# A change to a kernel

A Trainium2 kernel in raw Bass. Each change is traced through the code before it is run; then its result is given, and at the end why.

## The inputs

From the reference program:

~~~python
D_MODEL = 2048
BATCH = 1
SEQ = 256
DEPTH = 1
MIX_WIDTH = D_MODEL
HEAD_DIM = 128
ATTN_WIDTH = MIX_WIDTH // 2
ATTN_HEADS = ATTN_WIDTH // HEAD_DIM
POOL_WIDTH = MIX_WIDTH - ATTN_WIDTH
POOL_WINDOWS = (2, 4, 8, 16)
POOL_GROUPS = len(POOL_WINDOWS)
POOL_GROUP_WIDTH = POOL_WIDTH // POOL_GROUPS
IN_WIDTH = 3 * ATTN_WIDTH + POOL_WIDTH
MOBA_BLOCK = 256
MOBA_TOPK = 3
Q_CHUNK = 64
REL_BUCKETS = 32
REL_MAX_DIST = 1024
D_FF = 256 * ((8 * D_MODEL // 3 + 255) // 256)
CONV_WIDTH = 3
EPS = 1e-6
NEG = -1e30
DEPTH_2 = 2
N_META = 16
GRID_W = 64
EPS_2 = 1e-5
N_EVEN = (DEPTH_2 + 1) // 2
N_ODD = DEPTH_2 // 2
SSD_HEAD_DIM = 64
SSD_WIDTH = D_MODEL
SSD_HEADS = SSD_WIDTH // SSD_HEAD_DIM
SSD_GROUPS = 8
SSD_STATE = 128
SSD_GN = SSD_GROUPS * SSD_STATE
SSD_CONV = 5
SSD_CONV_CH = SSD_WIDTH + 2 * SSD_GN
CHUNK = 128
CONV_WIDTH_2 = D_MODEL
CONV_KERNEL = 31
IN_E = sum(IN_E_SIZES)
OUT_E = SSD_WIDTH + CONV_WIDTH_2
NA_HEAD_DIM = 64
NA_WIDTH = D_MODEL
NA_KH = 8
NA_KW = 16
def setup_inputs(seed=0):
    out = dict(first_inputs(seed))
    for name, value in second_inputs(seed + 1).items():
        if name != "x":
            out[name + "_2"] = value
    return out
def setup_inputs(seed=0):
    import zlib
    import numpy as np
    out = dict(_drawn_inputs(seed))
    spreads = {}
    factors = {'attn_norm_g': 3.832,
     'q_norm_g': 8.0,
     'k_norm_g': 8.0,
     'ffn_norm_g': 3.633,
     'conv_b': 7.642,
     'e_norm_g_2': 3.909,
     'e_conv_b_2': 3.938,
     'e_ssd_norm_g_2': 6.029,
     'e_dw_b_2': 8.0,
     'e_ln_g_2': 8.0,
     'e_ln_b_2': 8.0,
     'o_norm_g_2': 8.0,
     'o_rpb_2': 8.0,
     'final_norm_g_2': 22.183,
     'e_D_2': 64.0}
    for name, (base, spread) in spreads.items():
        noise = np.random.default_rng([zlib.crc32(name.encode()), seed]).standard_normal(out[name].shape)
        drawn = base * np.exp(spread * noise) if base else spread * noise
        out[name] = __import__('jax').numpy.asarray(drawn.astype(out[name].dtype))
    for name, factor in factors.items():
        out[name] = (out[name] * factor).astype(out[name].dtype)
    return out
~~~

## The kernel

This version passes the check below. Parts that the changes do not touch are left out, as marked.

~~~python
from contextlib import ExitStack
import concourse.bass as bass
import numpy as np
from concourse import mybir
P = 128
D = 2048
KT = D // P
META = 16
SEQ = 256
TOK = META + SEQ
HEADS = 8
FF = 5632
FT = FF // P
RING = 4
CW = 8 * P
LEAD = 3
# ... lines 17 to 19 left out
TAPS = 31
# ... lines 21 to 27 left out
ADD, SUB, MUL, MAX = ALU.add, ALU.subtract, ALU.mult, ALU.max
# ... lines 29 to 50 left out
DW = (432, 656)
YSEGS = (((0, 0, 272), (P, 272, 144), (2 * P, 416, 16)), ((0, 0, 128), (0, 128, 256), (0, 384, 272)))
def program(nc, io):
    ctx = ExitStack()
    with ctx:
        base = 16512
        arena = [base]
        def at(name, cols, dtype=F32, offset=None):
            size = 2 if dtype == BF16 else 4
            shape, n = [P, cols], cols * size
            if offset is None:
                offset = arena[0]
                arena[0] += -(-n // 32) * 32
            return nc.alloc_sbuf_tensor_at(name, shape, dtype, offset=offset)
        raw = [at(f"raw{s}", CW) for s in range(RING)]
        whi = [at(f"whi{s}", CW, F32R) for s in range(RING)]
        wlo = [at(f"wlo{s}", CW, F32R) for s in range(RING)]
# ... lines 68 to 70 left out
        Y = arena[0]
# ... lines 72 to 84 left out
        U = arena[0]
# ... lines 86 to 110 left out
        yah = at("yah", KT * TOK, F32R, Y)
        yal = at("yal", KT * TOK, F32R, Y + 17408)
        cx = at("cx", 32 * TOK, F32, Y + 34816)
        zb = at("zb", KT * TOK, F32, Y + 34816)
        uc = at("uc", KT * TOK, F32, Y + 52224)
        ybh = at("ybh", KT * TOK, F32R, Y + 52224)
        ybl = at("ybl", KT * TOK, F32R, Y + 34816)
        w = Y + 69632
# ... lines 119 to 127 left out
        dtr = at("dtr", 3 * 64, F32, U + 1088)
        acsr = at("acsr", 3 * 64, F32, U + 1088 + 768)
        xr = [at(f"xr{n}", 3 * SEQ, F32, w + n * 3072) for n in range(2)]
        cbm = [at(f"cbm{n}", DW[n], F32, w + 6144 + n * 1728) for n in range(2)]
# ... lines 132 to 146 stand in the diff
        mean = at("mean", TOK, F32, w + 7744)
        lacc = at("lacc", TOK, F32, w + 8832)
        lrs = at("lrs", TOK, F32, w + 9920)
        ars = at("ars", TOK, F32, w + 11008)
        lt = at("lt", TOK, F32, w + 12096)
        le = at("le", TOK, F32, w + 13184)
        yt = at("yt", TOK, F32, w + 14272)
        lsq = at("lsq", 2 * TOK, F32, w + 15360)
        oh = at("oh", KT * SEQ, F32R, Y)
        ol = at("ol", KT * SEQ, F32R, Y + 16384)
        n0 = Y + 34816
# ... lines 158 to 168 left out
        nez = at("nez", SEQ, F32, n0 + 18240)
        no = at("no", SEQ, F32, n0 + 19264)
        result = at("result", KT * SEQ, F32, n0 + 20480)
        brows = nc.dram_tensor("bias_rows", (P, HEADS * 384), F32, kind="Internal").ap()
# ... lines 173 to 178 stand in the diff
                sems[name] = ctx.enter_context(nc.semaphore(name))
            return sems[name]
        for s_ in range(RING):
            sem(f"raw_in{s_}")
        def chunk(phase, i, j):
            return i * PHASES[phase][1] + (first(phase, 1) + j)
        def turn(phase, i, j):
            return i * (PHASES[phase][1] // RING) + (first(phase, 1) + j) // RING
# ... lines 187 to 190 left out
        def wait_chunk_done(eng, phase, i, j):
            eng.wait_ge(sem("chunk_done"), chunk(phase, i, j) + (1 + RING))
        def wait_lo(eng, phase, i, j):
            eng.wait_ge(sem("lo_done"), chunk(phase, i, j) + (1 + RING))
        class Chain:
# ... lines 196 to 198 left out
            def begin(self, i=0, per=0, start=0):
                self.i, self.per, self.start, self.k = i, per, start, 0
            def mark(self, ins):
                ins.then_inc(self.sem, 1)
                self.k += 1
            def wait(self, back=0):
                n = self.base + self.k - back
                if self.per:
                    n = self.i * self.per + (n - self.start * self.per)
                self.eng.wait_ge(self.sem, n)
            def link(self, ins):
                self.mark(ins)
                self.wait()
            def end(self, n=1):
                assert self.per in (0, self.k), f"{self.k} steps, not {self.per}"
                self.base += n * self.k
                self.begin()
        def tok(t, k, i, per, off, n, wide=TOK):
            if isinstance(i, int):
                o = (per * i + k) * wide + off
                return t[:, o:o + n]
            return t[:, bass.ds(i * (per * wide) + (k * wide + off), n)]
# ... lines 221 to 225 left out
        def ncol(t, k, i, per, rows=P):
# ... lines 227 to 232 left out
        def _(sp):
# ... lines 234 to 236 left out
            sp.dma_start(raw[0][:, :], io["w_qkvp"][0][:, 0:CW]).then_inc(sem("raw_in0"), 16)
            sp.dma_start(x[:, half:2 * half], io["x_tok"][:, half:2 * half]).then_inc(sem("x_in2"), 16)
            def load(phase, i, j, weights, tiles, k, off, width):
                s = j % RING
                sp.wait_ge(sem("lo_done"), chunk(phase, i, j) + 1)
                n = i * tiles + k
                src = weights[n] if isinstance(n, int) else \
                    weights[bass.ds(n, 1), :, :].rearrange("a p n -> p (a n)")
                sp.dma_start(raw[s][:, 0:width], src[:, off:off + width]).then_inc(sem(f"raw_in{s}"), 16)
# ... lines 246 to 278 left out
            def rpb_row(n):
                src = bass.AP(tensor=io["rpb"].tensor, offset=(4 + n) * P,
                              ap=[[15 * P, 2 * NPAIR], [0, 64], [1, P]])
                sp.dma_start(nrows[:, n].rearrange("h (q n) -> h q n", q=64),
                             src).then_inc(sem("nrows_out"), 16)
# ... lines 284 to 299 left out
            with sp.Fori(0, NPAIR) as i:
                for j in range(4):
                    load("na", i, j, io["w_na"], 4, j // 2, (j % 2) * CW, CW)
                sp.wait_ge(sem("chunk_done"), chunk("na", 0, 0) + RING)
                sp.wait_ge(sem("btr_free"), i * 2 + 2)
                for h in range(2):
                    for half in range(2):
                        rows = nrows[bass.ds(i * 2 + h, 1), 1 - half:7 - half, 63:63 + 64 * (P - 1)]
                        rows = rows.rearrange("a r (q n) -> q (a r) n", n=P - 1)[:, :, 0:64]
                        sp.dma_start(btr[64 * half:64 * half + 64, 384 * h:384 * h + 384].rearrange(
                            "q (r n) -> q r n", r=6), rows).then_inc(sem("btr_in"), 16)
# ... lines 311 to 313 left out
            for n in range(4):
                sp.wait_ge(sem("result_ready"), 4 * (n + 1))
                o = slice(n * 4 * SEQ, (n + 1) * 4 * SEQ)
# ... lines 317 to 319 left out
        def _(pool):
            pool.sem_inc(sem("btr_free"), 2)
            def decay_rows(g, v, dst):
                k, d = divmod(v, 2)
# ... lines 324 to 358 stand in the diff
                for h in range(2):
                    o = slice(384 * h, 384 * h + 384)
                    ins = nc.gpsimd.tensor_tensor(btm[:, o], btr[:, o], cmask[:, :], ADD)
                    ins.then_inc(sem("btr_free"), 1)
        @block.scalar
        def _(act):
# ... lines 365 to 372 left out
            def split(phase, i, j, lead=LEAD):
                s = (j + lead) % RING
                act.wait_ge(sem(f"raw_in{s}"), turn(phase, i, j + lead) * 16 + 16)
                act.wait_ge(sem("chunk_done"), chunk(phase, i, j) + (lead + 1))
                A.copy(whi[s][:, :], raw[s][:, :]).then_inc(sem("hi_done"), 1)
            def evacuated(phase, i, k):
                act.wait_ge(sem("bank_free"), tile(phase, i, k) + 3)
            def square(src, k, n):
                act.wait_ge(sem("acc_done"), n + 1)
                A.activation(sq[:, k * TOK:k * TOK + TOK], src, ACT.Square).then_inc(sem("sq_done"), 1)
# ... lines 383 to 386 left out
            def gate(out, src, func, ready, scale=1.0):
                A.activation(out, src, func, scale=scale).then_inc(sem(ready), 1)
# ... lines 389 to 411 left out
            for j in range(LEAD):
# ... lines 413 to 421 left out
                A.copy(whi[j][:, :], raw[j][:, :]).then_inc(sem("hi_done"), 1)
# ... lines 423 to 484 left out
            A.activation(ea[0:64, 0:1], vcol("a_log", rows=64), ACT.Exp)
            A.activation(dtb[0:64, :], dta[0:64, :], ACT.Exp, scale=-1.0).then_inc(sem("dt_exp"), 1)
            def xbc(i, before):
                split("xbc", i, 0)
                if before:
                    act.wait_ge(sem("c5_ready"), i * 2)
                    gate(tok(cx, -1, i, 2, 0, TOK), c5[1][:, :], ACT.Silu, "cx_ready")
                split("xbc", i, 1)
                split("xbc", i, 2)
                act.wait_ge(sem("c5_ready"), i * 2 + 1)
                gate(tok(cx, 0, i, 2, 0, TOK), c5[0][:, :], ACT.Silu, "cx_ready")
                split("xbc", i, 3)
            table(SILU)
            xbc(0, False)
            with act.Fori(1, 16) as i:
                xbc(i, True)
# ... lines 501 to 507 stand in the diff
                    act.wait_ge(sem("y_done"), i * 4 + (v + 1))
                    for h in range(2):
                        for n, ((rows, o, w_), (t0, _, _)) in enumerate(zip(SEGS[1], YSEGS[1])):
                            ins = A.activation(eb[0:rows, h * DW[1] + o:h * DW[1] + o + w_],
                                               rows_of[v][0:rows, h * TOK + t0:h * TOK + t0 + w_],
                                               ACT.Relu, scale=-1.0,
                                               bias=ncol(acsr, n * 64 + 32 + 2 * k + h, i, 4, rows))
                    ins.then_inc(sem("folded"), 1)
# ... lines 516 to 522 stand in the diff
                             scale=(1.0, -1.0)[d]).then_inc(sem("e_done"), 1)
            def zexp(i, k):
                evacuated("ssd", i, k)
# ... lines 526 to 549 stand in the diff
                    split("glu", i, j)
# ... lines 551 to 565 stand in the diff
            for j in range(4):
                split("outa", 0, j)
            with act.Fori(0, 8) as i:
                for k in range(2):
                    act.wait_ge(sem("ln_diff"), i * 2 + (k + 1))
                    act.wait_ge(sem("ln_acc"), i * 2 + (k + 1))
                    A.activation(lsq[:, k * TOK:k * TOK + TOK], tok(uc, k, i, 2, 0, TOK),
                                 ACT.Square).then_inc(sem("ln_sq"), 1)
            norm(4)
            ch.end()
            def outa(i, splits):
                for j in range(4):
                    if splits:
                        split("outa", i, j)
                    if j in (0, 2):
                        act.wait_ge(sem("lt_ready"), i * 2 + (j // 2 + 1))
                        gate(le[:, :], lt[:, :], ACT.Silu, "le_ready")
# ... lines 583 to 627 left out
        def _(pe):
            T = nc.tensor
            pe.sem_inc(sem("chunk_done"), RING)
# ... lines 631 to 645 left out
            def stream_x(phase, i, j, off=0, n=TOK):
                product(phase, i, j, j // 2, xh, xl, ktiles(j), TOK, off, n, j % 2 == 0, j % 2 == 1)
# ... lines 648 to 722 left out
            stream_x("up", 0, 0, META, SEQ)
            pe.wait_ge(sem("xs_ready"), 16 + 16)
            stream_x("up", 0, 1, META, SEQ)
            pe.wait_ge(sem("acc_done"), 2 + 32)
            norm(1)
            stream_x("up", 0, 2, META, SEQ)
            stream_x("up", 0, 3, META, SEQ)
            with pe.Fori(1, 44) as i:
                for j in range(4):
                    stream_x("up", i, j, META, SEQ)
            with pe.Fori(0, 8) as i:
# ... lines 734 to 736 left out
                    product("down", i, j, j // 6, fh, fl, kts, SEQ, 0, SEQ, j % 6 == 0, j % 6 == 5)
            for j in range(4):
                pe.wait_ge(sem("xs_ready"), 32 + 4 * (j + 1))
                if j == 3:
# ... lines 741 to 749 stand in the diff
                            ident[0:64, 0:64])
# ... lines 751 to 756 stand in the diff
                T.matmul(bank[6][:, 0:TOK], bg[:, 0:P], c_all, start=True, stop=True)
                T.matmul(bank[7][:, 0:TOK], bg[:, P:2 * P], c_all, start=True, stop=True)
                T.matmul(bank[5][0:16, 0:TOK], bg[:, 2 * P:TOK], c_all, start=True, stop=True
                         ).then_inc(sem("cb_done"), 1)
                for k in range(2):
                    for n in range(2):
                        T.transpose(bank[4][:, n * SEQ + k * P:n * SEQ + k * P + P],
# ... lines 764 to 797 stand in the diff
            pe.wait_ge(sem("acc_done"), 2 + 64)
            norm(3)
            pe.wait_ge(sem("ya_ready"), 16)
# ... lines 801 to 807 stand in the diff
                            j % 2 == 1)
            outa(0)
            pe.wait_ge(sem("ln_acc"), 2 + 16)
            T.matmul(bank[2][:, 0:TOK], ones[:, :], lacc[:, :], start=True,
                     stop=True).then_inc(sem("ss_done"), 1)
            with pe.Fori(1, 8) as i:
                outa(i)
            with pe.Fori(0, 8) as i:
# ... lines 816 to 887 left out
        def _(dve):
            V = nc.vector
            ch = Chain(dve, "vector_steps")
            dve.sem_inc(sem("lo_done"), RING)
            dve.sem_inc(sem("bank_free"), 2)
            dve.sem_inc(sem("acc_done"), 2)
            dve.sem_inc(sem("ln_acc"), 2)
            dve.sem_inc(sem("btm_free"), 1)
            def split(phase, i, j, lead=LEAD):
                s = (j + lead) % RING
                dve.wait_ge(sem("hi_done"), chunk(phase, i, j) + (lead + 1))
                V.tensor_tensor(wlo[s][:, :], raw[s][:, :], whi[s][:, :].bitcast(F32),
                                SUB).then_inc(sem("lo_done"), 1)
# ... lines 901 to 907 left out
            def both(src, hi_, lo_, gain):
                ch.link(V.tensor_scalar(hi_, src, gain, None, MUL))
                return V.scalar_tensor_tensor(out=lo_, in0=src, scalar=gain, in1=hi_.bitcast(F32),
                                              op0=MUL, op1=SUB)
# ... lines 912 to 914 left out
            def add_square(k, n):
                dve.wait_ge(sem("sq_done"), n + 1)
                dve.wait_ge(sem("acc_done"), n + 2)
                V.tensor_tensor(acc[:, :], acc[:, :], sq[:, k * TOK:k * TOK + TOK],
                                ADD).then_inc(sem("acc_done"), 1)
# ... lines 920 to 924 left out
            def norm(n, out, e, src=None, temp=acc):
                dve.wait_ge(sem("ss_done"), n + 1)
                V.tensor_scalar(nv[:, :], bank[2][:, 0:TOK], 1.0 / D, e, MUL,
                                ADD).then_inc(sem("nv_ready"), 1)
# ... lines 929 to 934 left out
            for half in range(2):
                dve.wait_ge(sem(("x_in", "x_in2")[half]), 16)
                with dve.Fori(4 * half, 4 * half + 4) as i:
                    for k in range(2):
                        dve.wait_ge(sem("xh_ready"), i * 2 + (k + 1))
                        V.scalar_tensor_tensor(out=tok(xl, k, i, 2, 0, TOK), in0=tok(x, k, i, 2, 0, TOK),
                                               scalar=vcol("g_attn", k, i, 2),
                                               in1=tok(xh, k, i, 2, 0, TOK).bitcast(F32),
                                               op0=MUL, op1=SUB).then_inc(sem("xs_ready"), 1)
                        add_square(k, i * 2 + k)
                for s in ((0,), (1, 2))[half]:
                    dve.wait_ge(sem("hi_done"), s + 1)
                    V.tensor_tensor(wlo[s][:, :], raw[s][:, :], whi[s][:, :].bitcast(F32),
                                    SUB).then_inc(sem("lo_done"), 1)
# ... lines 949 to 981 left out
            def qkv(i, attn):
# ... lines 983 to 998 left out
                V.tensor_scalar(vq[:, :], bank[2][:, :], 1.0 / P, EPS1, MUL,
                                ADD).then_inc(sem("vq_ready"), 1)
# ... lines 1001 to 1028 left out
            def mix(g, src, shift):
                w_ = 2 << g
                for k in range(2):
# ... lines 1032 to 1035 left out
                    ins = V.scalar_tensor_tensor(out=praw[:, m:m + SEQ], in0=src[:, t:t + SEQ],
# ... lines 1037 to 1048 left out
            for n in range(8):
                dve.wait_ge(sem("pool_mm"), n + 1)
                src, o = pbank("pool", n)[:, 0:SEQ], slice((8 + n) * SEQ, (9 + n) * SEQ)
                gain = vcol("pool_scale", n)
                ch.link(V.tensor_scalar(fh[:, o], src, gain, None, MUL))
                V.scalar_tensor_tensor(out=fl[:, o], in0=src, scalar=gain, in1=fh[:, o].bitcast(F32),
                                       op0=MUL, op1=SUB).then_inc(sem("bank_free"), 1)
            dve.wait_ge(sem("bank_free"), tile("pool", 0, 7) + 3)
            for n in range(8):
                dve.sem_inc(sem("y_ready"), 1)
# ... lines 1059 to 1100 left out
            with dve.Fori(0, 44) as i:
# ... lines 1102 to 1112 left out
                both_of(cg[:, :], tok(fh, 0, i, 1, 0, SEQ, SEQ),
                        tok(fl, 0, i, 1, 0, SEQ, SEQ)).then_inc(sem("f_ready"), 1)
# ... lines 1115 to 1141 left out
            V.tensor_tensor(acs[32:64, :], dta[32:64, :], acs[32:64, :],
                            SUB).then_inc(sem("acs_ready"), 1)
            for n in range(2):
                ch.mark(V.memset(pad5[n][:, 0:2], 0.0))
                ch.link(V.memset(pad5[n][:, TOK + 2:TOK + 4], 0.0))
            ch.end()
            def conv5(i, k):
                split("xbc", i, 2 * k)
                split("xbc", i, 2 * k + 1)
                scaled("xbc", i, 2 * k + 1, k, pad5[k][:, 2:TOK + 2], rs[0])
                def c(n):
                    return vcol("conv5", 6 * k + n, i, 12)
                if not isinstance(i, int):
                    dve.wait_ge(sem("cx_ready"), i * 2 + (k - 1))
                ch.link(V.tensor_scalar(c5[k][:, :], pad5[k][:, 0:TOK], c(0), c(5), MUL, ADD))
                for n in range(1, 5):
                    ins = V.scalar_tensor_tensor(out=c5[k][:, :], in0=pad5[k][:, n:n + TOK],
                                                 scalar=c(n), in1=c5[k][:, :], op0=MUL, op1=ADD)
# ... lines 1160 to 1198 stand in the diff
                    for n, ((rows, o, w_), (t0, _, _)) in enumerate(zip(SEGS[d], YSEGS[d])):
                        m0 = 0 if d == 0 else (3 - n) * P
                        ins = V.tensor_tensor(cbm[d][0:rows, o:o + w_],
                                              bank[(6, 7, 5)[n]][0:rows, t0:t0 + w_],
                                              tri[0:rows, m0:m0 + w_], MUL)
                ch.link(ins)
            def turned(i):
                dve.wait_ge(sem("y_done"), i * 4 + 2)
                for d in range(2):
                    dt_ = dtr[:, 96 * d + 12 * i:96 * d + 12 * i + 12] if isinstance(i, int) else \
                        dtr[:, bass.ds(i * 12 + 96 * d, 12)]
                    dt_ = dt_.rearrange("p (h n) -> p n h", n=3)
                    for k in range(2):
                        V.tensor_tensor(
                            xr[d][0:16, 2 * SEQ + k * P:2 * SEQ + k * P + P].rearrange("p (h c) -> p h c", h=2),
                            bank[6 + k][0:16, TOK:TOK + P].rearrange("p (h c) -> p h c", h=2),
                            dt_[0:16, 2, 2 * k:2 * k + 2].unsqueeze(2).to_broadcast([16, 2, 64]), MUL)
                    V.tensor_tensor(
                        xr[d][:, 0:2 * SEQ].rearrange("p (n h c) -> p n h c", n=2, h=4),
# ... lines 1218 to 1292 stand in the diff
                                                  MUL, ADD)
                        elif n == 1:
# ... lines 1295 to 1319 stand in the diff
            ch.end()
            for j in range(1, 4):
                split("outa", 0, j)
            with dve.Fori(0, 8) as i:
                for k in range(2):
                    uct = tok(uc, k, i, 2, 0, TOK)
                    V.tensor_tensor(uct, uct, mean[:, :], SUB).then_inc(sem("ln_diff"), 1)
                for k in range(2):
                    dve.wait_ge(sem("ln_sq"), i * 2 + (k + 1))
                    dve.wait_ge(sem("ln_acc"), i * 2 + (k + 2))
                    V.tensor_tensor(lacc[:, :], lacc[:, :], lsq[:, k * TOK:k * TOK + TOK],
                                    ADD).then_inc(sem("ln_acc"), 1)
            norm(4, lrs, EPS2)
            ch.end()
            def outa(i, splits):
                for k in range(2):
                    if splits:
                        split("outa", i, 2 * k)
                    uct, zbt = tok(uc, k, i, 2, 0, TOK), tok(zb, k, i, 2, 0, TOK)
                    ch.link(V.scalar_tensor_tensor(out=lt[:, :], in0=uct, scalar=vcol("ln_g", k, i, 2),
                                                   in1=lrs[:, :], op0=MUL, op1=MUL))
                    V.tensor_scalar(lt[:, :], lt[:, :], vcol("ln_b", k, i, 2), None,
                                    ADD).then_inc(sem("lt_ready"), 1)
                    if splits:
                        split("outa", i, 2 * k + 1)
                    wait_chunk_done(dve, "outa", i, 2 * k + 1)
                    freed("outa", i, k, V.tensor_tensor(yt[:, :], pbank("outa", k)[:, 0:TOK],
                                                        ars[:, :], MUL))
# ... lines 1348 to 1352 left out
                    both_of(lt[:, :], tok(ybh, k, i, 2, 0, TOK),
                            tok(ybl, k, i, 2, 0, TOK)).then_inc(sem("yb_ready"), 1)
# ... lines 1355 to 1366 left out
            def nsoft_in(i, u):
# ... lines 1368 to 1373 left out
                ins = V.tensor_tensor(nsc[b_][:, META:TOK], bank[3 + b_][:, META:TOK],
# ... lines 1375 to 1468 left out
def _layout(i):
# ... lines 1470 to 1476 left out
    c31 = _cols(np.concatenate([i["e_dw_w_2"][0], i["e_dw_b_2"]], axis=0))
# ... lines 1478 to 1492 left out
    z_b, v_, g_ = (at_dt + 64 + D * k for k in range(3))
    w_dt = np.concatenate([e_in[:, at_dt:at_dt + 64], np.zeros((D, 64), f)], axis=1)
    glu = [_tiles(e_in[:, o:o + D]) for o in (g_, v_, z_b)]
    glu = np.stack(glu, axis=1).reshape(-1, P, D)
# ... lines 1497 to 1529 left out
def kernel(**inputs):
# ... lines 1531 to 1535 left out
    io = {k: nc.dram_tensor(k, a.shape, mybir.dt.from_np(a.dtype), kind="ExternalInput").ap()
          for k, a in arrays.items()}
    io["out"] = nc.dram_tensor("out", (P, KT * SEQ), F32, kind="ExternalOutput").ap()
# ... lines 1539 to 1542 left out
~~~

## The check

Each version is built for the chip and then run in the instruction-level simulator with its race detector on. The run must end, and the outputs must be finite and agree with the reference within bounds. A version can fail by a data race, a semaphore race, a deadlock, NaN or inf, wrong values, a read of memory that it has not written, or a refusal by the build. The simulator fills memory that was never written with NaN and refuses most reads of bytes that still belong to an earlier tile.

## Change 1, to the kernel above

~~~diff
--- before.py
+++ after.py
@@ -132,15 +132,15 @@
         ef = at("ef", 2 * DW[0], F32, w + 10496)
         eb = at("eb", 2 * DW[1], F32, w + 13952)
         ez = at("ez", TOK, F32, w + 19200)
-        nst_ = at("nst_", 12, F32, w + 20288)
         za, bg = [nv, nt], rs[1]
         xs = [at(f"xs{n}", TOK, F32, U + 2624 + n * 1088) for n in range(2)]
+        efa = [ef, at("ef_a", 2 * DW[0], F32, Y + 8 * TOK * 4)]
+        efb = [ef, at("ef_b", 2 * DW[0], F32, Y + 34816 + 24 * TOK * 4)]
         bca = [at(f"bca{v}", 2 * TOK, F32, Y + 17408 + (8 + 2 * v) * TOK * 4) for v in range(4)]
         bcb = [at(f"bcb{v}", 2 * TOK, F32, Y + 34816 + (0, 2, 4, 16)[v] * TOK * 4) for v in range(4)]
         gt = at("gt", TOK, F32, w)
         vt2 = at("vt2", TOK, F32, w + 1088)
         zt = at("zt", TOK, F32, w + 2176)
-        eg = at("eg", TOK, F32, w + 3264)
         c31 = at("c31", TOK, F32, w + 4352)
         u31 = at("u31", TOK + 30, F32, w + 5440)
         lsum = at("lsum", TOK, F32, w + 6656)
@@ -173,6 +173,8 @@
         arows = nc.dram_tensor("decay_rows", (64, TOK), F32, kind="Internal").ap()
         nrows = nc.dram_tensor("rpb_rows", (2 * NPAIR, 7, 64 * P), F32, kind="Internal").ap()
         bank = [ctx.enter_context(nc.psum_tensor(f"bank{n}", [P, 512], F32)) for n in range(8)]
+        tapped, peg, pez, psum_l = ([bank[3][:, 0:TOK], bank[4][:, 0:TOK]], bank[5][:, 0:TOK],
+                                    bank[6][:, 0:TOK], bank[7][:, 0:TOK])
         sems = {}
         def sem(name):
             if name not in sems:
@@ -324,35 +326,53 @@
                 row = arows[32 * d + 4 * g + 2 * k:32 * d + 4 * g + 2 * k + 2, :]
                 row = row.rearrange("h n -> (h n)").unsqueeze(0).to_broadcast([P, 2 * TOK])
                 nc.gpsimd.dma_start(dst[v][:, :], row).then_inc(sem(f"bc_in{v}"), 16)
-            def clamp(i, v, rows_of):
+            def clamp(i, v):
+                rows_of, e_ = ((bca, efa), (bcb, efb))[i // 4]
                 pool.wait_ge(sem(f"bc_in{v}"), i * 16 + 16)
-                pool.wait_ge(sem("y_done"), i * 4 + (v + 1))
-                pool.wait_ge(sem("nst_ready"), i + 1)
+                if i:
+                    pool.wait_ge(sem("y_done"), i * 4 + (v - 1))
                 for h in range(2):
                     for n, ((rows, o, w_), (t0, _, _)) in enumerate(zip(SEGS[0], YSEGS[0])):
+                        c = n * 64 + 4 * i + v + h
                         ins = nc.gpsimd.tensor_scalar(
-                            ef[0:rows, h * DW[0] + o:h * DW[0] + o + w_],
+                            e_[v // 2][0:rows, h * DW[0] + o:h * DW[0] + o + w_],
                             rows_of[v][0:rows, h * TOK + t0:h * TOK + t0 + w_],
-                            nst_[0:rows, n * 4 + v + h:n * 4 + v + h + 1], 0.0, ADD, ALU.min)
+                            acsr[0:rows, c:c + 1], 0.0, SUB, ALU.min)
                 ins.then_inc(sem("clamped"), 1)
-            def group(i, here, there):
-                for v in (0, 2):
-                    clamp(i, v, here)
-                    pool.wait_ge(sem("clamped"), i * 2 + (v // 2 + 1))
-                    decay_rows(i + 1, v, there)
-                    pool.wait_ge(sem("folded"), i * 2 + (v // 2 + 1))
-                    decay_rows(i + 1, v + 1, there)
             pool.wait_ge(sem("acs_ready"), 1)
             nc.gpsimd.dma_start(arows[:, :], acs[0:64, :]).then_inc(sem("acs_out"), 16)
             pool.wait_ge(sem("acs_out"), 16)
             for v in range(4):
                 decay_rows(0, v, bca)
-            for i in range(7):
+            pool.wait_ge(sem("dtr_ready"), 1)
+            for i in range(8):
+                there = bca if i < 3 else bcb
                 if i == 3:
                     pool.wait_ge(sem("ya_ready"), 6)
-                group(i, bca if i < 4 else bcb, bca if i < 3 else bcb)
-            clamp(7, 0, bcb)
-            clamp(7, 2, bcb)
+                clamp(i, 0)
+                if i < 7:
+                    pool.wait_ge(sem("clamped"), 2 * i + 1)
+                    decay_rows(i + 1, 0, there)
+                if i:
+                    pool.wait_ge(sem("folded"), 2 * i)
+                    decay_rows(i, 3, bca if i < 4 else bcb)
+                if i == 4:
+                    pool.wait_ge(sem("efb_ready"), 2)
+                clamp(i, 2)
+                if i < 7:
+                    pool.wait_ge(sem("clamped"), 2 * i + 2)
+                    decay_rows(i + 1, 2, there)
+                    pool.wait_ge(sem("folded"), 2 * i + 1)
+                    decay_rows(i + 1, 1, there)
+            def split(phase, i, j, lead=LEAD):
+                s = (j + lead) % RING
+                pool.wait_ge(sem("hi_done"), chunk(phase, i, j) + (lead + 1))
+                nc.gpsimd.tensor_tensor(wlo[s][:, :], raw[s][:, :], whi[s][:, :].bitcast(F32),
+                                        SUB).then_inc(sem("lo_done"), 1)
+            pool.wait_ge(sem("lo_done"), chunk("glu", 0, 0) + (LEAD + RING))
+            with pool.Fori(0, 8) as i:
+                for j in range(12):
+                    split("glu", i, j)
             with pool.Fori(0, NPAIR) as i:
                 pool.wait_ge(sem("btr_in"), i * 64 + 64)
                 pool.wait_ge(sem("btm_free"), i + 1)
@@ -501,7 +521,7 @@
             act.wait_ge(sem("c5_ready"), 32)
             gate(tok(cx, 31, 0, 2, 0, TOK), c5[1][:, :], ACT.Silu, "cx_ready")
             table(EXP_TANH)
-            def decay(i, v, rows_of):
+            def decay(i, v, rows_of, e_of):
                 k, d = divmod(v, 2)
                 if d:
                     act.wait_ge(sem(f"bc_in{v}"), i * 16 + 16)
@@ -516,7 +536,7 @@
                     act.wait_ge(sem("folded"), i * 2 + (k + 1))
                 else:
                     act.wait_ge(sem("clamped"), i * 2 + (k + 1))
-                e_ = (ef, eb)[d][:, :].rearrange("p (h n) -> p h n", h=2)
+                e_ = (e_of[k], eb)[d][:, :].rearrange("p (h n) -> p h n", h=2)
                 wide = SEGS[d][2][1]
                 A.activation(e_[:, :, 0:wide], e_[:, :, 0:wide], ACT.Exp, scale=(1.0, -1.0)[d])
                 A.activation(e_[0:16, :, wide:DW[d]], e_[0:16, :, wide:DW[d]], ACT.Exp,
@@ -526,24 +546,27 @@
                 gate(ez[:, :], za[k][:, :], ACT.Tanh, "ez_ready", 0.5)
             def ysquare(i, k):
                 act.wait_ge(sem("y1_ready"), i * 2 + (k + 1))
-                square(za[k][:, :], k, i * 2 + (16 * 3 + k))
-            def group(i, rows_of):
+                square(za[k % 2][:, :], k % 2, i * 2 + (16 * 3 + k))
+            def group(i, rows_of, e_of, before=True):
+                decay(i, 0, rows_of, e_of)
                 split("ssd", i, 0)
-                decay(i, 0, rows_of)
+                decay(i, 1, rows_of, e_of)
                 split("ssd", i, 1)
-                decay(i, 1, rows_of)
+                decay(i, 2, rows_of, e_of)
+                split("ssd", i, 2)
+                if before:
+                    ysquare(i, -1)
                 zexp(i, 0)
-                split("ssd", i, 2)
-                decay(i, 2, rows_of)
+                decay(i, 3, rows_of, e_of)
                 ysquare(i, 0)
                 split("ssd", i, 3)
-                decay(i, 3, rows_of)
                 zexp(i, 1)
-                ysquare(i, 1)
-            with act.Fori(0, 4) as i:
-                group(i, bca)
+            group(0, bca, efa, False)
+            with act.Fori(1, 4) as i:
+                group(i, bca, efa)
             with act.Fori(4, 8) as i:
-                group(i, bcb)
+                group(i, bcb, efb)
+            ysquare(8, -1)
             table(SIGMOID)
             def glu(i, before):
                 for j in range(12):
@@ -551,15 +574,15 @@
                     m, jj = divmod(j, 6)
                     if jj == 3:
                         evacuated("glu", i, 3 * m)
-                        gate(eg[:, :], gt[:, :], ACT.Sigmoid, "eg_ready")
+                        gate(peg, gt[:, :], ACT.Sigmoid, "eg_ready")
                     if jj == 1 and (m or before):
                         evacuated("glu", i, 3 * m - 1)
-                        gate(le[:, :], zt[:, :], ACT.Sigmoid, "ezb_ready")
+                        gate(pez, zt[:, :], ACT.Sigmoid, "ezb_ready")
             glu(0, False)
             with act.Fori(1, 8) as i:
                 glu(i, True)
             evacuated("glu", 7, 5)
-            gate(le[:, :], zt[:, :], ACT.Sigmoid, "ezb_ready")
+            gate(pez, zt[:, :], ACT.Sigmoid, "ezb_ready")
             table(EXP_LN)
             norm(3)
             ch.end()
@@ -741,9 +764,9 @@
                     pe.wait_ge(sem("acc_done"), 2 + 48)
                     norm(2)
                 product("dt", 0, j, 0, xh, xl, ktiles(j, 4, 16, 4), TOK, 0, TOK, j == 0, j == 3)
-            with pe.Fori(0, 16) as i:
-                for j in range(4):
-                    stream_x("xbc", i, j)
+            pe.sem_inc(sem("y_done"), 2)
+            for j in range(4):
+                stream_x("xbc", 0, j)
             pe.wait_ge(sem("acs_ready"), 1)
             for n in range(3):
                 T.transpose(bank[3][0:BK[n], 64 * n:64 * n + 64], dtx[0:64, n * P:n * P + BK[n]],
@@ -751,6 +774,9 @@
                 ins = T.transpose(bank[4][0:BK[n], 64 * n:64 * n + 64], acs[0:64, n * P:n * P + BK[n]],
                                   ident[0:64, 0:64])
             ins.then_inc(sem("dt_turned"), 1)
+            with pe.Fori(1, 16) as i:
+                for j in range(4):
+                    stream_x("xbc", i, j)
             def similarity(i):
                 pe.wait_ge(sem("staged"), i + 1)
                 c_all = tok(cx, 24, i, 1, 0, TOK)
@@ -764,34 +790,38 @@
                                     xs[k][:, n * P:n * P + P], ident[:, :])
                     ins = T.transpose(bank[6 + k][0:16, TOK:TOK + P], xs[k][:, 2 * P:TOK], ident[:, :])
                 ins.then_inc(sem("xt_done"), 1)
-            def outputs(i, v):
+            def outputs(i, v, e_of):
                 pe.wait_ge(sem("m_ready"), i * 4 + (v + 2))
                 k, d = divmod(v, 2)
                 for h in range(2):
                     for n, (t0, o, w_) in enumerate(YSEGS[d]):
                         c = n * SEQ + k * P + 64 * h
                         ins = T.matmul(bank[2 + k][64 * h:64 * h + 64, t0:t0 + w_], xr[d][:, c:c + 64],
-                                       (ef, eb)[d][:, h * DW[d] + o:h * DW[d] + o + w_],
+                                       (e_of[k], eb)[d][:, h * DW[d] + o:h * DW[d] + o + w_],
                                        start=d == 0 and n == 0, stop=d == 1 and n == 2)
                 ins.then_inc(sem("y_done"), 1)
-            def group(i, more):
-                stream_x("ssd", i, 0)
-                stream_x("ssd", i, 1)
+            def group(i, e_of, more=True):
                 pe.wait_ge(sem("xr_ready"), i * 2 + 1)
-                outputs(i, 0)
+                outputs(i, 0, e_of)
                 stream_x("ssd", i, 2)
                 pe.wait_ge(sem("xr_ready"), i * 2 + 2)
-                outputs(i, 1)
+                outputs(i, 1, e_of)
                 if more:
                     similarity(i + 1)
-                outputs(i, 2)
+                outputs(i, 2, e_of)
                 stream_x("ssd", i, 3)
-                outputs(i, 3)
-            pe.sem_inc(sem("y_done"), 2)
+                outputs(i, 3, e_of)
+                if more:
+                    stream_x("ssd", i, 4)
+                    stream_x("ssd", i, 5)
             similarity(0)
-            with pe.Fori(0, 7) as i:
-                group(i, True)
-            group(7, False)
+            stream_x("ssd", 0, 0)
+            stream_x("ssd", 0, 1)
+            with pe.Fori(0, 4) as i:
+                group(i, efa)
+            with pe.Fori(4, 7) as i:
+                group(i, efb)
+            group(7, efb, False)
             with pe.Fori(0, 8) as i:
                 for j in range(12):
                     stream_x("glu", i, j)
@@ -801,7 +831,7 @@
             def outa(i):
                 for j in range(4):
                     if j == 2 and isinstance(i, int):
-                        pe.wait_ge(sem("lsum_ready"), 16)
+                        pe.wait_ge(sem("lsum_ready"), 1)
                         T.matmul(bank[3][:, 0:TOK], ones[:, :], lsum[:, :], start=True,
                                  stop=True).then_inc(sem("mean_done"), 1)
                     product("outa", i, j, j // 2, yah, yal, ktiles(j), TOK, 0, TOK, j % 2 == 0,
@@ -1160,39 +1190,33 @@
                     if n < 4:
                         ch.link(ins)
                 ins.then_inc(sem("c5_ready"), 1)
+            for e_ in efa:
+                for h in range(2):
+                    ch.mark(V.memset(e_[:, h * DW[0] + 416:h * DW[0] + 432], 0.0))
+            for h in range(2):
+                ch.mark(V.memset(eb[:, h * DW[1] + 384:h * DW[1] + 656], 0.0))
             conv5(0, 0)
             conv5(0, 1)
-            ch.end()
-            with dve.Fori(1, 16) as i:
+            dve.wait_ge(sem("dt_turned"), 1)
+            by_head = dtr[:, :].rearrange("p (g n) -> p n g", n=3)
+            ch.link(V.memset(acsr[:, P:P + 64], 0.0))
+            V.tensor_copy(by_head[:, 0:2, :], bank[3][:, 0:P].rearrange("p (n g) -> p n g", n=2))
+            V.tensor_copy(by_head[0:16, 2, :], bank[3][0:16, P:P + 64])
+            V.tensor_copy(acsr[:, 0:P], bank[4][:, 0:P])
+            V.tensor_copy(acsr[0:16, P:P + 64], bank[4][0:16, P:P + 64]).then_inc(sem("dtr_ready"), 1)
+            dve.wait_ge(sem("dtr_ready"), 1)
+            ch.end()
+            dve.sem_inc(sem("m_ready"), 1)
+            with dve.Fori(1, 15) as i:
                 ch.begin(i, 8, 1)
                 conv5(i, 0)
                 conv5(i, 1)
-            ch.end(15)
-            dve.wait_ge(sem("cx_ready"), 32)
-            dve.wait_ge(sem("dt_turned"), 1)
-            by_head = dtr[:, :].rearrange("p (g n) -> p n g", n=3)
-            V.tensor_copy(by_head[:, 0:2, :], bank[3][:, 0:P].rearrange("p (n g) -> p n g", n=2))
-            V.tensor_copy(by_head[0:16, 2, :], bank[3][0:16, P:P + 64])
-            ch.link(V.memset(acsr[:, P:P + 64], 0.0))
-            ch.mark(V.tensor_copy(acsr[:, 0:P], bank[4][:, 0:P]))
-            ch.mark(V.tensor_copy(acsr[0:16, P:P + 64], bank[4][0:16, P:P + 64]))
-            for d in range(2):
-                ch.mark(V.memset(xr[d][:, 2 * SEQ:3 * SEQ], 0.0))
-            for h in range(2):
-                ch.mark(V.memset(ef[:, h * DW[0] + 416:h * DW[0] + 432], 0.0))
-                ch.mark(V.memset(eb[:, h * DW[1] + 384:h * DW[1] + 656], 0.0))
-            ch.wait()
-            ch.end()
-            dve.sem_inc(sem("m_ready"), 1)
-            def staged(i):
+            ch.end(14)
+            def staged(i, tiles=32):
+                dve.wait_ge(sem("cx_ready"), tiles)
                 V.tensor_copy(bg[:, :], tok(cx, 16, i, 1, 0, TOK))
                 V.tensor_copy(xs[0][:, :], tok(cx, 0, i, 2, 0, TOK))
                 V.tensor_copy(xs[1][:, :], tok(cx, 1, i, 2, 0, TOK)).then_inc(sem("staged"), 1)
-            def shifts(i):
-                src = acsr[:, :].rearrange("p (n d g) -> p n d g", n=3, d=2)
-                g_ = slice(4 * i, 4 * i + 4) if isinstance(i, int) else bass.ds(i * 4, 4)
-                V.tensor_scalar(nst_[:, :].rearrange("p (n g) -> p n g", n=3), src[:, :, 0, g_], -1.0, None,
-                                MUL).then_inc(sem("nst_ready"), 1)
             def masked(i):
                 dve.wait_ge(sem("xt_done"), i + 1)
                 for d in range(2):
@@ -1218,75 +1242,90 @@
                         bank[4][:, :].rearrange("p (n h c) -> p n h c", n=2, h=4),
                         dt_[:, 0:2, :].unsqueeze(3).to_broadcast([P, 2, 4, 64]),
                         MUL).then_inc(sem("xr_ready"), 1)
-            def weights(i, v):
+            def weights(i, v, e_of):
                 k, d = divmod(v, 2)
                 dve.wait_ge(sem("e_done"), i * 4 + (v + 1))
-                e_ = (ef, eb)[d][:, :].rearrange("p (h n) -> p h n", h=2)
+                e_ = (e_of[k], eb)[d][:, :].rearrange("p (h n) -> p h n", h=2)
                 for rows, o, w_ in SEGS[d]:
                     s_ = cbm[d][0:rows, o:o + w_].unsqueeze(1).to_broadcast([rows, 2, w_])
                     ins = V.tensor_tensor(e_[0:rows, :, o:o + w_], e_[0:rows, :, o:o + w_], s_, MUL)
                 ins.then_inc(sem("m_ready"), 1)
             def gated(i, k):
+                m = k % 2
                 dve.wait_ge(sem("ez_ready"), i * 2 + (k + 1))
-                ch.link(V.scalar_tensor_tensor(out=za[k][:, :], in0=ez[:, :], scalar=1.0,
-                                               in1=za[k][:, :], op0=ADD, op1=MUL))
+                ch.link(V.scalar_tensor_tensor(out=za[m][:, :], in0=ez[:, :], scalar=1.0,
+                                               in1=za[m][:, :], op0=ADD, op1=MUL))
                 dve.wait_ge(sem("y_done"), i * 4 + (2 * k + 4))
                 ch.link(V.scalar_tensor_tensor(out=ez[:, :], in0=tok(cx, k, i, 2, 0, TOK),
                                                scalar=vcol("d_skip", k, i, 2),
-                                               in1=bank[2 + k][:, 0:TOK], op0=MUL, op1=ADD))
-                V.scalar_tensor_tensor(out=za[k][:, :], in0=ez[:, :], scalar=0.5, in1=za[k][:, :],
+                                               in1=bank[2 + m][:, 0:TOK], op0=MUL, op1=ADD))
+                V.scalar_tensor_tensor(out=za[m][:, :], in0=ez[:, :], scalar=0.5, in1=za[m][:, :],
                                        op0=MUL, op1=MUL).then_inc(sem("y1_ready"), 1)
                 dve.wait_ge(sem("y1_ready"), i * 2 + (k + 1))
-                both(za[k][:, :], tok(yah, k, i, 2, 0, TOK), tok(yal, k, i, 2, 0, TOK),
+                both(za[m][:, :], tok(yah, k, i, 2, 0, TOK), tok(yal, k, i, 2, 0, TOK),
                      vcol("g_ssd", k, i, 2)).then_inc(sem("ya_ready"), 1)
                 dve.wait_ge(sem("ya_ready"), i * 2 + (k + 1))
-                add_square(k, i * 2 + (16 * 3 + k))
-            def group(i, more):
+                add_square(m, i * 2 + (16 * 3 + k))
+            def group(i, e_of, before=True, more=True):
+                masked(i)
+                weights(i, 0, e_of)
+                turned(i)
                 split("ssd", i, 0)
-                masked(i)
-                weights(i, 0)
-                turned(i)
+                if before:
+                    gated(i, -1)
                 split("ssd", i, 1)
-                weights(i, 1)
+                weights(i, 1, e_of)
                 if more:
                     staged(i + 1)
                 scaled("ssd", i, 1, 0, za[0][:, :], rs[0])
+                weights(i, 2, e_of)
                 split("ssd", i, 2)
-                weights(i, 2)
                 gated(i, 0)
-                if more:
-                    shifts(i + 1)
                 split("ssd", i, 3)
-                weights(i, 3)
+                weights(i, 3, e_of)
                 scaled("ssd", i, 3, 1, za[1][:, :], rs[0])
-                gated(i, 1)
-            staged(0)
-            shifts(0)
-            with dve.Fori(0, 7) as i:
-                ch.begin(i, 7)
-                group(i, True)
-            ch.end(7)
-            group(7, False)
+            staged(0, 25)
+            conv5(15, 0)
+            conv5(15, 1)
+            dve.wait_ge(sem("c5_ready"), 32)
+            for d in range(2):
+                ch.mark(V.memset(xr[d][:, 2 * SEQ:3 * SEQ], 0.0))
+            ch.wait()
+            ch.end()
+            group(0, efa, before=False)
+            ch.end()
+            with dve.Fori(1, 3) as i:
+                ch.begin(i, 7, 1)
+                group(i, efa)
+            ch.end(2)
+            dve.wait_ge(sem("xt_done"), 4)
+            for h in range(2):
+                V.memset(efb[1][:, h * DW[0] + 416:h * DW[0] + 432], 0.0).then_inc(sem("efb_ready"), 1)
+            group(3, efa)
+            ch.end()
+            with dve.Fori(4, 7) as i:
+                ch.begin(i, 7, 4)
+                group(i, efb)
+            ch.end(3)
+            group(7, efb, more=False)
+            gated(8, -1)
             ch.end()
             ch.mark(V.memset(u31[:, 0:15], 0.0))
             ch.mark(V.memset(u31[:, TOK + 15:TOK + 30], 0.0))
             ch.mark(V.memset(lacc[:, :], 0.0))
-            ch.link(V.memset(lsum[:, :], 0.0))
+            ch.link(V.memset(psum_l, 0.0))
             ch.end()
             with dve.Fori(0, 8) as i:
-                ch.begin(i, 2 * (1 + TAPS + 1 + 1))
+                ch.begin(i, 2 * (1 + TAPS + 1 + 1 + 1))
                 for m in range(2):
-                    split("glu", i, 6 * m)
-                    split("glu", i, 6 * m + 1)
                     scaled("glu", i, 6 * m + 1, 3 * m, gt[:, :], rs[0])
-                    split("glu", i, 6 * m + 2)
-                    split("glu", i, 6 * m + 3)
                     scaled("glu", i, 6 * m + 3, 3 * m + 1, vt2[:, :], rs[0])
                     dve.wait_ge(sem("eg_ready"), i * 2 + (m + 1))
-                    ch.link(V.tensor_tensor(u31[:, 15:TOK + 15], vt2[:, :], eg[:, :], MUL))
+                    ch.link(V.tensor_tensor(u31[:, 15:TOK + 15], vt2[:, :], peg, MUL))
                     uct = tok(uc, m, i, 2, 0, TOK)
                     def tap(n):
-                        out = uct if n % 2 == 0 else c31[:, :]
+                        acc_ = tapped[n % 2]
+                        out = c31[:, :] if n == TAPS - 2 else acc_
                         src, c = u31[:, n:n + TOK], vcol("conv31", 32 * m + n, i, 64)
                         if n == 0:
                             ins = V.tensor_scalar(out, src, c, vcol("conv31", 32 * m + TAPS, i, 64),
@@ -1295,25 +1334,23 @@
                             ins = V.tensor_scalar(out, src, c, None, MUL)
                         else:
                             ch.wait(back=1)
-                            ins = V.scalar_tensor_tensor(out=out, in0=src, scalar=c, in1=out, op0=MUL,
+                            ins = V.scalar_tensor_tensor(out=out, in0=src, scalar=c, in1=acc_, op0=MUL,
                                                          op1=ADD)
                         ch.mark(ins)
-                    for n in range(8):
+                    for n in range(16):
                         tap(n)
-                    split("glu", i, 6 * m + 4)
-                    for n in range(8, 16):
-                        tap(n)
-                    split("glu", i, 6 * m + 5)
                     scaled("glu", i, 6 * m + 5, 3 * m + 2, zt[:, :], rs[0])
                     for n in range(16, TAPS):
                         tap(n)
                     ch.wait()
-                    ch.link(V.tensor_tensor(uct, uct, c31[:, :], ADD))
-                    V.tensor_tensor(lsum[:, :], lsum[:, :], uct, ADD).then_inc(sem("lsum_ready"), 1)
+                    ch.link(V.tensor_tensor(uct, tapped[0], c31[:, :], ADD))
+                    ch.link(V.tensor_tensor(psum_l, psum_l, uct, ADD))
                     dve.wait_ge(sem("ezb_ready"), i * 2 + (m + 1))
-                    ch.link(V.tensor_tensor(tok(zb, m, i, 2, 0, TOK), zt[:, :], le[:, :], MUL))
+                    ch.link(V.tensor_tensor(tok(zb, m, i, 2, 0, TOK), zt[:, :], pez, MUL))
             ch.end(8)
+            V.tensor_copy(lsum[:, :], psum_l).then_inc(sem("lsum_ready"), 1)
             norm(3, ars, EPS2)
+            dve.wait_ge(sem("lo_done"), chunk("outa", 0, 0) + (LEAD + RING))
             split("outa", 0, 0)
             dve.wait_ge(sem("mean_done"), 1)
             ch.link(V.tensor_scalar(mean[:, :], bank[3][:, 0:TOK], 1.0 / D, None, MUL))
~~~

### Trace

1. Hunks in order.
   - Allocations: `nst_` and `eg` go. `efa` = [`ef`, `ef_a` at Y+8704] and `efb` = [`ef`, `ef_b` over `cx` tiles 24 onward] arrive.
   - PSUM names: `tapped` is banks 3 and 4, `peg` bank 5, `pez` bank 6, `psum_l` bank 7.
   - Pool: `clamp` reads `acsr` directly with SUB, its `y_done` wait loosens, the group loop is re-ordered, `efb_ready` is new, and the `glu` split moves here.
   - ACT: `decay` takes `e_of`. In `group` the k=1 square moves to the next trip as `ysquare(i, -1)`. The sigmoid gates write PSUM.
   - PE: the dt transposes move after `xbc` trip 0, `ssd` chunks are loaded ahead, and `lsum_ready` becomes 1.
   - DVE: memsets and dt copies move early, conv5(15) moves after `staged(0, 25)`, `shifts` goes, `gated` of k=1 moves to the next trip as `gated(i, -1)`, and glu taps accumulate in PSUM.

2. `efa[1]` over `yah`. A tile is 272*4 = 1088 bytes. `ef_a` starts at tile 8 and has 2*432*4 = 3456 bytes, so it covers tiles 8 to 11. `gated` writes yah tile 2i+k, so tile 8 comes with `gated(4, 0)`. Before it, `gated(4, -1)` waits `y_done` at 16 + 2 = 18, which is the preset 2 plus all 16 outputs of groups 0 to 3. The last matmul reading `ef_a` is done by then.

3. `efb[1]` over `cx` tiles 24 to 27, the C tiles of groups 0 to 3. Their last reader is `similarity(3)`. DVE waits `xt_done` 4 before the pad memsets, and Pool waits `efb_ready` 2 before `clamp(4, 2)`. The Trainium skill's TensorE page says that matmuls complete in program order, so `xt_done` covers the C reads too.

4. Chain counts. A `conv5` pair links 2*4 = 8 steps. A full group links 1 in `masked` and 3 in each of two `gated` calls, which makes 7. Group 0 has 4 and is closed alone by `ch.end()`. Glu has 2*(1+31+1+1+1), as `ch.begin` says. These agree.

5. Operands of the PSUM taps. With TAPS = 31, step n = 29 reads `tapped[1]` and writes `c31`; n = 30 stays in `tapped[0]`; then `uct = tapped[0] + c31`. Each instruction has one PSUM tensor input and fp32 output, which the PSUM page of the Trainium skill allows. `psum_l` is set to 0.0 by a memset before its first read.

6. Pool ordering for the first trips. i=0: `clamp(0, 0)` makes `clamped` 1, `clamp(0, 2)` makes it 2, then `folded` 1 comes from ACT's `decay(0, 1)`. i=1: `clamp(1, 0)` waits `y_done` at 4 - 1 = 3, that is output (0,0), which PE issues after `xr_ready` 1 and `m_ready` 2. Then `folded` 2 follows from `decay(0, 3)`. Does DVE reach those? Group 0 issues `weights(0, 0)`, `turned(0)`, `weights(0, 1)`, `staged(1)`, and so on, with nothing needed from Pool trip 1. No cycle here.

7. The bcb switch at i = 3. Pool's kept lines are `if i == 3:` / `pool.wait_ge(sem("ya_ready"), 6)`, and the next call is `clamp(i, 0)`. The wait protects `cx` tiles 0 to 5, which `bcb[0..2]` overwrite. Who makes `ya_ready` 6, and when?
   - Each `gated` call increments it once, at the `both(...)` line, and itself waits `i * 2 + (k + 1)`.
   - Group 0 (`before=False`): `gated(0, 0)` gives 1.
   - Group 1: `gated(1, -1)` gives 2, `gated(1, 0)` gives 3.
   - Group 2: `gated(2, -1)` gives 4, `gated(2, 0)` gives 5.
   - Group 3: `gated(3, -1)` gives 6.
   
   In the old order `gated(2, 1)` closed group 2, so 6 arrived before group 3 began. Now the sixth increment lies inside group 3.

8. Does group 3 need Pool before that `gated(3, -1)`? DVE's order is `masked(i)`, `weights(i, 0, e_of)`, `turned(i)`, `split("ssd", i, 0)`, then `if before: gated(i, -1)`. `weights(3, 0)` does `dve.wait_ge(sem("e_done"), i * 4 + (v + 1))`, which is 13. Groups 0 to 2 give 12 increments. The thirteenth is ACT's `decay(3, 0)`, now first in ACT's group 3.

9. `decay(3, 0)` has d = 0, so it takes `act.wait_ge(sem("clamped"), i * 2 + (k + 1))`, which is 7. Pool's clamps of trips 0, 1 and 2 give 6. The seventh is `clamp(3, 0)`, which stands behind the `ya_ready` 6 wait. The circle is: Pool waits for `gated(3, -1)`; DVE stands before it in `weights(3, 0)`; that waits for ACT's `decay(3, 0)`; that waits for Pool's `clamp(3, 0)`.

10. Could another increment break it? `ya_ready` has one printed source, and PE's wait for 16 equals 16 `gated` calls, so no preset fits. The DVE presets printed are `lo_done`, `bank_free`, `acc_done`, `ln_acc` and `btm_free`. Every engine's queue is in program order at its waits, so DVE cannot pass `weights(3, 0)` to reach `gated(3, -1)`. The same circle stands on every schedule.

11. Remaining places, briefly. ACT's next write of `peg` waits for a later `scaled` on DVE, which follows the linked read; `pez` likewise. `u31` lies over `xr`, but `gated(8, -1)` waits `y_done` 34, all of PE's outputs. PE's mean product waits `lsum_ready` 1, set by the single copy after the last `psum_l` add. What earlier phases keep at Y+8704 when the early pad memsets run lies in left-out lines.

12. Weighing. No earlier race shows in the printed lines up to group 3. The circle over `ya_ready`, `e_done` and `clamped` is certain and stops the run in group 3, before any output is complete. The forecast is a deadlock of Pool, DVE and ACT, with PE waiting behind them for `m_ready`.

Verdict before the run: it deadlocks (chance of passing: 3 in 100).

### Result

The version deadlocked.

~~~text
DeadlockException: Deadlock detected!
simulate(): machine quiescent with 18 timeline(s) still parked — deadlock:
  core 0 I-1045: parked on SemWait { wait: SyncWait { sync_type: semaphore, id: 129, ant_name: Some("ya_ready"), wait_mode: sem_ge_imm, wait_value: Some(6), wait_reg: None }, receive_overhead_ns: 8 }
  core 0 I-1853: parked on SemWait { wait: SyncWait { sync_type: semaphore, id: 126, ant_name: Some("clamped"), wait_mode: sem_ge_reg, wait_value: None, wait_reg: Some("Activation_tmp_1850") }, receive_overhead_ns: 8 }
  core 0 I-7575: parked on SemWait { wait: SyncWait { sync_type: semaphore, id: 154, ant_name: Some("e_done"), wait_mode: sem_ge_imm, wait_value: Some(13), wait_reg: None }, receive_overhead_ns: 7 }
[cut]
~~~

## Trying a fix

Steps 7 to 9 found this fault. Pool is parked on `ya_ready` 6 before `clamp(3, 0)`, ACT on `clamped`, DVE on `e_done` 13. The wait must guard the `bcb` writes, whose first is `decay_rows(4, 0, bcb)`, without holding back the clamp that reads only `bca`.

~~~diff
--- before.py
+++ after.py
@@ -348,7 +348,7 @@
             for i in range(8):
                 there = bca if i < 3 else bcb
+                clamp(i, 0)
                 if i == 3:
                     pool.wait_ge(sem("ya_ready"), 6)
-                clamp(i, 0)
                 if i < 7:
                     pool.wait_ge(sem("clamped"), 2 * i + 1)
~~~

`clamp(3, 0)` now raises `clamped` to 7, so `decay(3, 0)`, `weights(3, 0)` and then `gated(3, -1)` can run. That call raises `ya_ready` to 6 before its own wait for the square, so it needs no later Pool step. All `bcb` writes still follow the wait, and tile 5 has been read by then. The remaining risk is a hidden fault in group 3 or later, or an overlap placed by left-out lines, such as the early pad memsets. Chance of passing: 77 in 100.

The patched version passed the check.

The pass confirms that the circle is gone; the patched version was not run on a chip. It cures the fault and keeps the postponed `gated` calls. `decay_rows(4, 0, bcb)` overwrites tiles 0 and 1 and needs only `ya_ready` 2, so 6 orders it later than its bytes require; `decay_rows(4, 2, bcb)` does need 6. The cause's "reads only `bca`" is false: `clamp` also reads `acsr`. The early pad memsets were not tested alone.

## Why change 1 failed

The rule, from the code, is that a wait must not precede work its own increment needs. In the first kernel `gated(2, 1)` closed group 2, so the count was complete before group 3 and the wait could stand ahead of the clamp. A chip would hang too: the Trainium skill's hang page names unsatisfiable semaphore waits as a cause (not run).

The trace in hindsight. The forecast was right, and steps 7 to 9 decided it.

Step 12 is false in "with PE waiting behind them for `m_ready`": `group` on PE first waits `xr_ready` at 3*2 + 1 = 7, which `turned(3)` gives after `weights(3, 0)`; six come before. Step 10 is false in "The DVE presets printed are" five names: `dve.sem_inc(sem("m_ready"), 1)` is printed too, with no effect on the circle. Step 5 is false in "Each instruction has one PSUM tensor input": taps 0 and 1 are `tensor_scalar` on `u31`, which lies in SBUF, and read none from PSUM. At most one holds, so the operands stay legal.

Step 11 on `peg` and `pez` rests on `scaled`, whose body is left out. Its doubt on Y+8704 was open after the deadlock; the patched version keeps `ef_a` and the early memsets there and passes.

To carry over. When a producer call is moved later, recount each semaphore wait that it feeds, and check that the moved increment does not need, directly or through other engines, work queued behind that wait on the waiting engine.
